# A change to a kernel

A Trainium2 kernel in raw Bass. Each change is traced through the code before it is run; then its result is given, and at the end why.

## The inputs

From the reference program:

~~~python
D_MODEL = 2048
BATCH = 1
SEQ = 256
DEPTH = 1
MEM_LEN = 256
EPS = 1e-6
D_FF = 5504
MLA_HEADS = 8
MLA_NOPE = 128
MLA_ROPE = 64
MLA_QK = MLA_NOPE + MLA_ROPE
MLA_V = 128
MLA_Q_RANK = 512
MLA_KV_RANK = 256
ROPE_BASE = 10000.0
Q_BLOCK = 128
HG_HEADS = 8
HG_DK = 128
HG_DV = 128
HG_CHUNK = 64
MLA_WIDTH = MLA_HEADS * MLA_V
HG_WIDTH = HG_HEADS * HG_DV
MIX_WIDTH = MLA_WIDTH + HG_WIDTH
HG_KW = HG_HEADS * HG_DK
IN_SIZES = (MLA_Q_RANK, MLA_KV_RANK, MLA_ROPE, HG_KW, HG_KW, HG_WIDTH, HG_WIDTH)
IN_COLS = int(sum(IN_SIZES))
IN_SPLITS = [int(v) for v in np.cumsum(IN_SIZES)[:-1]]
MEM_HEADS = 4
MEM_HD = 128
MEM_WIDTH = MEM_HEADS * MEM_HD
kernel_name = "hymba_mla_hgrn2_macaron_layer"
~~~

The reference program's inputs, by name, type and shape:

~~~text
x: float32 [1, 256, 2048]
mem: float32 [1, 256, 2048]
positions: int32 [1, 256]
ffn1_norm: float32 [1, 2048]
ffn1_w_gate: float32 [1, 2048, 5504]
ffn1_w_up: float32 [1, 2048, 5504]
ffn1_w_down: float32 [1, 5504, 2048]
mix_norm: float32 [1, 2048]
w_in: float32 [1, 2048, 4928]
mla_q_a_norm: float32 [1, 512]
mla_w_q_up: float32 [1, 512, 1536]
mla_kv_a_norm: float32 [1, 256]
mla_w_kv_up: float32 [1, 256, 2048]
mla_q_norm: float32 [1, 192]
mla_k_norm: float32 [1, 192]
mla_out_norm: float32 [1, 1024]
hg_lb_logits: float32 [2, 1024]
hg_out_norm: float32 [1, 128]
w_out: float32 [1, 2048, 2048]
xattn_norm: float32 [1, 2048]
mem_norm: float32 [1, 2048]
xattn_w_q: float32 [1, 2048, 512]
xattn_w_kv: float32 [1, 2048, 1024]
xattn_q_norm: float32 [1, 128]
xattn_k_norm: float32 [1, 128]
xattn_w_o: float32 [1, 512, 2048]
ffn2_norm: float32 [1, 2048]
ffn2_w_gate: float32 [1, 2048, 5504]
ffn2_w_up: float32 [1, 2048, 5504]
ffn2_w_down: float32 [1, 5504, 2048]
~~~

## The kernel

This version passes the check below. Parts that the changes do not touch are left out, as marked.

~~~python
from contextlib import ExitStack
from dataclasses import dataclass, field
import numpy as np
import concourse.bass as bass
from concourse import mybir
F32 = mybir.dt.float32
F32R = mybir.dt.float32r
I32 = mybir.dt.int32
U8 = mybir.dt.uint8
ALU = mybir.AluOpType
ACT = mybir.ActivationFunctionType
AX = mybir.AxisListType.X
P = 128
NW = 512
# ... lines 15 to 18 left out
RH = 32
HALF = P // 2
LEVELS = 8
# ... lines 22 to 28 left out
        self.eng, self.sem, self.n = eng, sem, 0
# ... lines 30 to 32 left out
    def wait(self):
        if self.n:
            self.eng.wait_ge(self.sem, self.n)
# ... lines 36 to 50 left out
class Duo:
    f: int
    up: bool
    half: int
    block: int
    width: int
    units: list
    plains: list
    raws: list = field(default_factory=list)
    firsts: list = field(default_factory=list)
    seconds: list = field(default_factory=list)
    def place(self, c):
        for n in range(max(len(self.units), len(self.plains))):
            if n < len(self.units):
                self.raws.append(c)
                c += 2
            if n < len(self.plains):
                self.firsts.append(c)
                c += 1
        for n in range(len(self.plains)):
            self.seconds.append(c)
            c += 1
        self.end = c
        return c
# ... lines 75 to 80 left out
def layer(nc, a, out):
    SEQ, D = a["x"].shape[1:]
    MEM = a["mem"].shape[1]
    FF = a["ffn1_w_gate"].shape[2]
    TT, MT = SEQ // P, MEM // P
    KD, DB = D // P, D // NW
    FT, FA = FF // P, 24
    HALVES = ((0, FA), (FA, FT - FA))
    ROPE = 2 * RH
    QR = a["mla_q_a_norm"].shape[1] // P
    KR = a["mla_kv_a_norm"].shape[1] // P
    QK = a["mla_q_norm"].shape[1]
    AH = a["mla_w_q_up"].shape[2] // QK
    HG = a["hg_lb_logits"].shape[1] // P
    HH = HG // 2
# ... lines 96 to 98 left out
    with ctx:
        def sb(name, shape, dt=F32):
            return ctx.enter_context(nc.sbuf_tensor(name, shape, dt))
        def sem(name):
            return ctx.enter_context(nc.semaphore(name))
# ... lines 104 to 109 left out
        one = sb("one", [P, 1])
        cs = sb("cos_sin", [P, 2, TT, RH])
        pe_gain = sb("pe_gain", [P, 2, ROPE])
        bound = sb("bound", [P, 2, HG])
        sums = sb("sums", [P, 82])
        rsq = sb("rsq", [P, 82])
        half = sb("minus_half", [P, 16])
        smax = sb("score_max", [P, 4, 4])
        ssum = sb("score_sum", [P, 4, 4])
        srec = sb("score_rec", [P, 4, 4])
        KB = 1024
        ring = -(-nc.sbuf_base // 64) * 64
# ... lines 122 to 132 stand in the diff
        def at(name, kb, shape, dt=F32):
            n = 4
            for v in shape[1:]:
                n *= v
            assert kb * KB + n <= slab_bytes, name
            return nc.alloc_sbuf_tensor_at(name, shape, dt, offset=base + int(kb * KB))
        hT_hi = at("hT_hi", 0, [P, KD, SEQ], F32R)
# ... lines 140 to 142 left out
        q_pe = at("q_pe", 28, [P, TT, AH, ROPE])
        probT = at("probT", 0, [P, 2, 6 * P])
        A0 = 32
        actT_hi = at("actT_hi", A0, [P, FA, SEQ], F32R)
# ... lines 147 to 159 stand in the diff
        qxT = at("qxT", A0 + 8, [P, 4, SEQ])
        lfT = at("lfT", A0 + 12, [P, 4, SEQ])
        wave = at("wave", A0 + 16, [P, 2, 4 * SEQ])
        AT = at("AT", A0 + 24, [P, HG, 3, P])
# ... lines 164 to 187 left out
        xqT = at("xqT", A0 + 24, [P, XH, SEQ])
        x_probT = at("x_probT", A0 + 28, [P, 2, TT, 4 * P])
# ... lines 190 to 202 stand in the diff
        tr = ctx.enter_context(nc.psum_tensor("tr", [P, 2, NW], F32))
        small = ctx.enter_context(nc.psum_tensor("small", [P, 2, NW], F32))
        loaded = [sem(f"raw_loaded{s}") for s in range(RAW)]
        hi_done = sem("hi_done")
        lo_done = sem("lo_done")
        slot_used = sem("slot_used")
        acc_taken = [sem("acc_taken0"), sem("acc_taken1")]
        tr_ready = [sem("tr_ready0"), sem("tr_ready1")]
        tr_taken = [sem("tr_taken0"), sem("tr_taken1")]
        t_hi = sem("turned_hi")
# ... lines 213 to 219 stand in the diff
        x_hi, x_lo = sem("x_turned_hi"), sem("x_turned_lo")
        memT_in = sem("memT_in")
        m_hi, m_lo = sem("mem_turned_hi"), sem("mem_turned_lo")
        out_done = sem("out_done")
        named = {}
        def ev(name):
            if name not in named:
                named[name] = sem(name)
            return named[name]
# ... lines 229 to 231 left out
        col, N_ROWS = {}, 0
# ... lines 233 to 246 left out
        slots, blocks, groups, splits, fills = {}, {}, {}, {}, {}
# ... lines 248 to 251 left out
        DUOS, FIRST, LAST, NAMES = [], {}, {}, {1: "x1", 2: "x4"}
        def number_ffn(f):
            number(slots, (f, "up", 0), 8)
            number(blocks, (f, "up", 0), 2)
# ... lines 256 to 262 stand in the diff
            LAST[f] = len(DUOS) - 1
            c = slots[f, "up", 0] + 8
            for duo in DUOS[FIRST[f]:]:
                number(slots, (f, duo.up, duo.half, duo.block), duo.place(c) - c)
# ... lines 267 to 316 left out
        for duo in DUOS:
            for r in duo.raws:
                fetches[r], fetches[r + 1] = 2 if duo.up else 1, 0
        M = slots["mix"]
        def landed(c):
# ... lines 322 to 328 stand in the diff
            return (f - 1) * (H_SUMS + sum(A_SUMS))
        def sums_number(m, n):
            return sums_before(DUOS[m].f) + H_SUMS + sum(A_SUMS[:DUOS[m].half]) + n
        def turns_in(d):
            return not (d.up and d.half == 1 and d.block == 0) and (d.up or d.block == 0)
        def turns_of(m):
            return sum(turns_in(d) for d in DUOS[:m])
        def turned_block(m):
            d = DUOS[m]
            b = d.block - 1 if d.up else -(-HALVES[d.half][1] // 4) - 1
            return b, min(4, HALVES[d.half][1] - 4 * b)
        def up_number(m):
# ... lines 341 to 352 stand in the diff
        ENTRY = {"x2": ("x_in", "mix_norm"), "x3": ("x_out", "xattn_norm"), "x4": ("x_o", "ffn2_norm")}
        LAST_BLOCK = {"x3": blocks["w_out"] + DB - 1, "x4": blocks["w_o"] + DB - 1}
        MIX_WIDTH = {n: NW for n in MIX}
        MIX_WIDTH["ckv"] = KR * P + ROPE
# ... lines 357 to 361 left out
        block = ctx.enter_context(nc.Block())
        @block.sync
        def _(sp):
# ... lines 365 to 372 left out
            def load_duos(f):
                wg, wu, wd = (a[f"ffn{f}_w_{n}"][0] for n in ("gate", "up", "down"))
                for m in range(FIRST[f], LAST[f] + 1):
                    d = DUOS[m]
                    f0 = HALVES[d.half][0]
                    def load_unit(c, k):
# ... lines 379 to 384 left out
                        else:
                            dst = raw[:, c % RAW, :].rearrange("p (k n) -> p k n", k=2)
                            sp.dma_start(dst, rows_of(wd, f0 + k, 2, slice(2 * d.block * NW, 2 * (d.block + 1) * NW))).then_inc(loaded[c % RAW], 16)
                    def load_plain(c, side, k, tiles):
# ... lines 389 to 391 left out
                        else:
                            j = 2 * d.block + side
                            load(c, 0, rows_of(wd, f0 + k, tiles, slice(j * NW, (j + 1) * NW)), tiles, NW)
                    for n, (k, tiles) in enumerate(d.plains):
                        if n < len(d.units):
# ... lines 397 to 412 stand in the diff
                    sp.dma_start(xT[:, k:k + n, :], a["x_turned"][:, k:k + n, :]).then_inc(done, 16)
                for k in range(4):
                    if k:
                        x_tiles(k, 1, xT_in[k])
                    sp.dma_start(raw[:, 0, k * NW:(k + 1) * NW], wg[k * P:(k + 1) * P, 0:NW]).then_inc(first_in[k], 16)
                x_tiles(4, 4, xT_in[4])
                sp.wait_ge(first_in[1], 16)
                for b, done in enumerate((first_in[4], loaded[1])):
                    dst = raw[:, 1, 2 * b * NW:2 * (b + 1) * NW].rearrange("p (k n) -> p k n", k=2)
                    sp.dma_start(dst, rows_of(wg, 4 + 2 * b, 2, slice(0, NW))).then_inc(done, 16)
                for s in range(2, 4):
                    sp.wait_ge(xT_in[2 + s], 16)
                    x_tiles(4 * s, 4, xT_in[3 + s])
                    load(s, 0, rows_of(wg, 4 * s, 4, slice(0, NW)), 4, NW)
                for s in range(2):
                    sp.wait_ge(loaded[2 + s], 16)
                    load(4 + s, 0, rows_of(wu, 4 * s, 4, slice(0, NW)), 4, NW)
                for t in range(TT):
                    sp.dma_start(x[:, t, :], a["x"][0, t * P:(t + 1) * P, :]).then_inc(x_in, 16)
# ... lines 432 to 449 stand in the diff
                for s in range(4):
                    load(M + 4 * b + s, 0, rows_of(a["w_in"][0], 4 * s, 4, slice(starts[n], starts[n] + MIX_WIDTH[n])), 4, MIX_WIDTH[n])
# ... lines 452 to 471 left out
            last = len(DUOS) - 1
# ... lines 473 to 563 left out
        def _(act):
            done = Done(act, act_done)
            flat_stage = stage[:].rearrange("p a b -> p (a b)")
            def hi(c, rep, tiles, width):
                c += rep
                for i, (k0, k1) in enumerate(halves(tiles)):
                    if c == 1 and i == 0:
                        act.wait_ge(first_in[4], 16)
                    else:
                        act.wait_ge(loaded[c % RAW], landed(c))
                    if c >= SPLIT:
                        act.wait_ge(slot_used, 2 * (c - SPLIT) + i + 1)
                    nc.scalar.activation(piece(w_hi, c % SPLIT, k0, k1, width), piece(raw, c % RAW, k0, k1, width), ACT.Copy).then_inc(hi_done, 1)
            def turned_hi(dst, tile0, g, rep, gain=None, tiles=4, same=False):
                for b in range(2):
                    m0, n = b * -(-tiles // 2), (-(-tiles // 2), tiles // 2)[b]
                    act.wait_ge(tr_ready[b], g + rep + 1)
                    if gain is None or same:
                        ins = nc.scalar.activation(dst[:, bass.ds(tile0 + m0, n), :], tr[:, b, 0:n * SEQ].rearrange("p (k t) -> p k t", k=n),
                                                   ACT.Copy, scale=1.0 if gain is None else gains[:, gain:gain + 1])
                    else:
                        for m in range(n):
                            k = tile0 + m0 + m
                            ins = nc.scalar.activation(dst[:, k, :], tr[:, b, m * SEQ:(m + 1) * SEQ], ACT.Copy,
                                                       scale=gains[:, gain + k:gain + k + 1])
                    ins.then_inc(t_hi, 1)
# ... lines 590 to 609 left out
            def entry(name, s):
                key, gain = ENTRY[name]
                if s == 2:
                    turned_hi(hT_hi, 4 * (DB - 1), groups[key] + DB - 1, 0, gain=col[gain])
                if s == 3:
                    if name == "x2":
                        act.wait_ge(ev("second_taken"), TT * (LAST[1] + 1))
                    else:
# ... lines 618 to 635 stand in the diff
            def hi_raw(c, width):
                act.wait_ge(loaded[c % RAW], landed(c))
                for i, (k0, k1) in enumerate(RAW_PARTS):
                    act.wait_ge(slot_used, 2 * (c - SPLIT) + i + 1)
                    nc.scalar.activation(piece(w_hi, c % SPLIT, k0, k1, width), piece(raw, c % RAW, k0, k1, width), ACT.Copy).then_inc(hi_done, 1)
            def hi_made(c, n, width):
                for i, (k0, k1) in enumerate(MADE_PARTS):
                    act.wait_ge(ev("combined"), 2 * n + i + 1)
                    act.wait_ge(slot_used, 2 * (c - SPLIT) + i + 1)
                    nc.scalar.activation(piece(w_hi, c % SPLIT, k0, k1, width), piece(raw, c % RAW, k0, k1, width), ACT.Copy).then_inc(hi_done, 1)
            def turn_round_hi(m, r):
# ... lines 647 to 655 stand in the diff
                act.wait_ge(slot_used, 2 * (DUOS[m].raws[-1] + 2))
                if DUOS[m].up and turns_in(DUOS[m]):
                    act.wait_ge(ev("nat_done"), turns_of(m) + 1)
                nc.scalar.activation(gate[:, 0, 0:width], PARTS[0][:, 0:width], ACT.Copy).then_inc(ev("first_part"), 1)
            def duos(f):
# ... lines 661 to 663 left out
                for m in range(m0, LAST[f] + 1):
# ... lines 665 to 677 left out
                    for n, (k, tiles) in enumerate(d.plains):
# ... lines 679 to 683 left out
                        hi(d.seconds[n], 0, tiles, w)
                        if n == 0 and u1 == len(d.plains):
                            first_part(m, w)
# ... lines 687 to 701 stand in the diff
                for s in range(7):
                    if f == 1 and s < 4:
# ... lines 704 to 709 left out
                        entry(name, s)
                if f == 1:
# ... lines 712 to 718 stand in the diff
                for t in range(TT):
                    ins = nc.scalar.activation(gate[:, t, :], acc[:, B % 2, t, :], ACT.Silu, scale=cols(rsq, name, t, 1))
                ins.then_inc(acc_taken[B % 2], 1)
            def first_slots(s):
                for k in range(4):
                    if s == 0:
# ... lines 725 to 727 left out
                        nc.scalar.activation(w_hi[:, 0, k * NW:(k + 1) * NW], raw[:, 0, k * NW:(k + 1) * NW], ACT.Copy).then_inc(first_hi, 1)
# ... lines 729 to 736 left out
            def x_turned(k):
                nc.scalar.activation(hT_hi[:, k, :], xT[:, k, :], ACT.Copy,
                                     scale=gains[:, col["ffn1_norm"] + k:col["ffn1_norm"] + k + 1]).then_inc(x_hi, 1)
            def mem_turned(q):
                act.wait_ge(memT_in, 16)
# ... lines 742 to 750 stand in the diff
            nc.scalar.dma_start(xT[:, 0, :], a["x_turned"][:, 0, :]).then_inc(xT_in[0], 16)
            act.wait_ge(pool_done, 1)
            nc.scalar.activation(ssum[:, 0, 0:1], half[:, 0:1], ACT.Copy)
            act.wait_ge(gains_in, 16)
            first_pair(1)
            duos(1)
            def mixer(m):
                if m == 0:
# ... lines 759 to 764 stand in the diff
                    kind, h = n[:2], n[-1]
                    if b == 0:
# ... lines 767 to 773 left out
                    if n in ("cq", "ckv"):
                        act.wait_ge(acc_taken[(blocks["mix"] + b) % 2], (blocks["mix"] + b) // 2 + 1)
                        src = gate if n == "cq" else ckv_nat[:, :, 0:KR * P]
# ... lines 777 to 953 left out
            def x_prob_turned(p):
                for t in range(TT):
                    act.wait_ge(tr_ready[t], groups["x_prob"] + p + 1)
                    nc.scalar.activation(x_probT[:, p, t, :], tr[:, t, :], ACT.Copy).then_inc(tr_taken[t], 1)
# ... lines 958 to 961 left out
            act.wait_ge(slot_used, 2 * (slots["mem_v"] + 4))
            nc.scalar.activation(memv[:, 0, :], acc[:, blocks["mem_v"] % 2, 0, :], ACT.Copy, scale=cols(rsq, "mem", 0, 1)).then_inc(ev("memv_taken"), 1)
            x_prob_turned(1)
            hi(slots["w_o"] + 1, 0, 4, NW)
# ... lines 966 to 973 stand in the diff
            first_pair(2)
            duos(2)
        @block.vector
        def _(dve):
# ... lines 978 to 986 left out
            def turned_lo(dst_hi, dst, tile0, g, rep, h, hrep, gain=None, tiles=4, same=False):
                for b in range(2):
                    m0, n = b * -(-tiles // 2), (-(-tiles // 2), tiles // 2)[b]
                    dve.wait_ge(t_hi, 2 * h + b + 1 + 2 * hrep)
                    at_, src = bass.ds(tile0 + m0, n), tr[:, b, 0:n * SEQ].rearrange("p (k t) -> p k t", k=n)
# ... lines 992 to 1008 left out
            def entry(name, s, c):
                key, gain = ENTRY[name]
                if s == 1 and name == "x2":
                    take_second(LAST[1])
                elif s == 1:
# ... lines 1014 to 1029 stand in the diff
                dve.wait_ge(slot_used, 2 * (c + 1 - RAW + 1))
                v.tensor_tensor(made[:, 0:2, :], b[:, 1:4:2, :], b[:, 0:2, :], ALU.subtract).then_inc(ev("combined"), 1)
                dve.wait_ge(ev("combined"), 2 * n + 1)
                done(v.tensor_tensor(made[:, 2, :], b[:, 3, :], made[:, 0, :], ALU.subtract))
                done.wait()
                v.tensor_tensor(made[:, 3, :], b[:, 2, :], made[:, 2, :], ALU.subtract).then_inc(ev("combined"), 1)
# ... lines 1036 to 1056 left out
                        v.tensor_tensor(nat[:, t, 0:w], acc[:, 1 - GB[d.f], t, 0:w], nat[:, t, 0:w], ALU.add).then_inc(ev("second_taken"), 1)
                    else:
                        at_ = slice((2 * d.block + 1) * NW, (2 * d.block + 2) * NW)
                        v.scalar_tensor_tensor(x[:, t, at_], acc[:, 1 - GB[d.f], t, :], 0.5, x[:, t, at_], ALU.mult, ALU.add).then_inc(ev("second_taken"), 1)
# ... lines 1061 to 1096 left out
            def duos(f):
# ... lines 1098 to 1102 left out
                for m in range(m0, LAST[f] + 1):
# ... lines 1104 to 1132 left out
                    for n, (k, tiles) in enumerate(d.plains):
                        if n == 2:
                            if not d.up:
                                add_parts(m)
                            take_first(m)
# ... lines 1138 to 1160 stand in the diff
                for s in range(8):
                    if f == 1 and s < 4:
# ... lines 1163 to 1166 left out
                        entry(name, s, c)
                    if s == 5:
# ... lines 1169 to 1178 stand in the diff
                    if s == 0:
                        dve.wait_ge(first_hi, k + 1)
                        v.tensor_tensor(w_lo[:, 0, k * NW:(k + 1) * NW], raw[:, 0, k * NW:(k + 1) * NW],
                                        w_hi[:, 0, k * NW:(k + 1) * NW].bitcast(F32), ALU.subtract).then_inc(first_lo, 1)
                if s == 0:
                    dve.wait_ge(first_lo, 4)
                    dve.sem_inc(lo_done, 2)
# ... lines 1186 to 1198 left out
            def memory_keys(s):
                k = memk_nat[:].rearrange("p t (h c) -> p (t h) c", h=XH)
                sq = memk[:].rearrange("p t (h c) -> p (t h) c", h=XH)
                if s == 2:
# ... lines 1203 to 1205 left out
                    v.tensor_reduce(cols(sums, "memk"), sq, AX, ALU.add).then_inc(ev("sums_memk"), 1)
                if s == 3:
# ... lines 1208 to 1219 stand in the diff
                    for t in range(TT):
                        done(v.tensor_scalar(ang[:, k, t * RH:(t + 1) * RH], freq[:], pos_f[:, t:t + 1], None, ALU.mult))
                done.wait()
                for k in range(2):
                    done(v.tensor_scalar(turns[:, k, :], ang[:, k, :], 1.0 / TWO_PI, 0.25 * k, ALU.mult, ALU.add))
                for shift in (ROUND, -ROUND):
                    done.wait()
                    done(v.tensor_scalar(turns[:], turns[:], shift, None, ALU.add))
                done.wait()
                for n, part in enumerate((PI_1, PI_2, PI_3)):
                    done(v.scalar_tensor_tensor(rest[:], turns[:], -part, ang[:] if n == 0 else rest[:], ALU.mult, ALU.add))
                    done.wait()
                done(v.tensor_scalar(rest[:, 1, :], rest[:, 1, :], TWO_PI / 4, None, ALU.add))
                done.wait()
                v.tensor_scalar(rest[:], rest[:], 3.1415925, -3.1415925, ALU.min, ALU.max).then_inc(ev("angles"), 1)
            def lower_bound():
                dve.wait_ge(ev("lb_exp"), 1)
                done(v.tensor_tensor(lbt[:, 5, :], lbt[:, 3, :], lbt[:, 4, :], ALU.add))
                done.wait()
                done(v.reciprocal(lbt[:, 0, :], lbt[:, 5, :]))
                done.wait()
                done(v.tensor_tensor(bound[:, 0, :], lbt[:, 3, :], lbt[:, 0, :], ALU.mult))
                done.wait()
                done(v.tensor_scalar(bound[:, 1, :], bound[:, 0, :], -1.0, 1.0, ALU.mult, ALU.add))
# ... lines 1244 to 1258 left out
            def step_take(k):
                h, l = divmod(k, STEPS)
                for b in range(2):
                    dve.wait_ge(small_ready[b], fills["steps"] + k + 1)
                    src = small[:, b, :].rearrange("p (h t) -> p h t", h=HH)
# ... lines 1264 to 1272 left out
                    else:
                        ins = v.tensor_copy(AT[:, h * HH + 2 * b:h * HH + 2 * b + 2, 2, :], src[:, 0:2, :])
                    ins.then_inc(small_taken[b], 1)
            def mixer(m):
                if m == 0:
# ... lines 1278 to 1283 stand in the diff
                            dve.wait_ge(tr_ready[b], groups[f"hf{h}"] + 1)
                            for i in range(2):
# ... lines 1286 to 1544 left out
        def _(pe):
# ... lines 1546 to 1582 left out
            def product(dst, lhs_hi, lhs_lo, c, k, width, first, last):
                wh = w_hi[:, c % SPLIT, k * NW:k * NW + width]
                wl = w_lo[:, c % RAW, k * NW:k * NW + width]
                mm(dst, lhs_hi, wh, start=first, stop=False)
                mm(dst, lhs_lo, wh, start=False, stop=False)
                return mm(dst, lhs_hi, wl, start=False, stop=last)
            def turn_round(m, r):
# ... lines 1590 to 1594 left out
                if m == FIRST[2] and r == 0:
                    pe.wait_ge(tr_taken[0], groups["x_o"] + DB)
# ... lines 1597 to 1601 left out
            def unit(m, n, middle=None):
                d = DUOS[m]
                c, k, w = d.raws[n], d.units[n], d.width
# ... lines 1605 to 1611 stand in the diff
                if first:
                    pe.wait_ge(ev("sums_split"), sums_before(d.f) + H_SUMS if d.up else sums_number(m, 0) + A_SUMS[d.half])
                    if after:
                        pe.wait_ge(ev("parts_taken"), m)
                    elif d.f == 2:
                        for t in range(TT):
                            pe.wait_ge(small_taken[t], fills["xattn"] + XH)
                        pe.wait_ge(tr_taken[1], groups["x_o"] + DB)
                pe.wait_ge(lo_done, 2 * c + 1)
                product(P1, *A11, c, 0, w, first, last).then_inc(slot_used, 1)
                if first:
                    if after:
                        pe.wait_ge(ev("first_taken"), TT * m)
                    else:
# ... lines 1626 to 1648 stand in the diff
                hi_, lo_ = (hT_hi, hT_lo) if d.up else (actT_hi, actT_lo)
                last, mid = n == len(d.plains) - 1, (tiles + 1) // 2
                for kk in range(tiles):
                    if kk in (0, mid):
                        pe.wait_ge(lo_done, 2 * c + (kk == mid) + 1)
# ... lines 1654 to 1682 left out
            def duos(f):
                for m in range(FIRST[f], LAST[f] + 1):
                    d, turns = DUOS[m], turns_in(DUOS[m])
# ... lines 1686 to 1715 left out
            def first_pair(f):
                c, B0 = slots[f, "up", 0], blocks[f, "up", 0]
                for b in range(2):
                    free(B0 + b)
                    for s in range(4):
                        pieces = None
                        if f == 1 and b == 0:
                            pe.wait_ge(x_lo, 4 * s + 1 if s == 0 else 4 * s + 4)
                            pieces = first_piece if s == 0 else None
# ... lines 1725 to 1755 left out
            def mixer(m):
                if m < 4:
                    entry("x2", m)
                if m % 4 == 0 and m:
                    b = m // 4 - 1
                    n = MIX[b] if b < len(MIX) else ""
                    if n in groups:
                        stands(blocks["mix"] + b)
                        src, tiles = {"hf": (gate, 4), "hq": (nat, 4), "cq": (gate, QR), "ck": (ckv_nat, KR)}[n[:2]]
# ... lines 1765 to 1990 left out
def constants():
    s, t = np.arange(P)[:, None], np.arange(P)[None, :]
    level_mask = np.zeros((P, LEVELS, P), np.int32)
# ... lines 1994 to 1996 left out
    causal = np.zeros((P, 2 * P), np.float32)
    causal[:, P:] = np.where(t <= s, 0.0, -1e30)
    freq = np.float32(10000.0) ** (-np.arange(RH, dtype=np.float32) / np.float32(RH))
# ... lines 2000 to 2030 left out
~~~

## The check

Each version is built for the chip and then run in the instruction-level simulator with its race detector on. The run must end, and the outputs must be finite and agree with the reference within bounds. A version can fail by a data race, a semaphore race, a deadlock, NaN or inf, wrong values, a read of memory that it has not written, or a refusal by the build. The simulator fills memory that was never written with NaN and refuses most reads of bytes that still belong to an earlier tile.

## Change 1, to the kernel above

~~~diff
--- before.py
+++ after.py
@@ -122,11 +122,8 @@
         sb("ring_fence", [P, (RAW * 8 * KB + ring - nc.sbuf_base) // 4])
         raw = nc.alloc_sbuf_tensor_at("w_raw", [P, RAW, 4 * NW], F32, offset=ring)
         w_lo = nc.alloc_sbuf_tensor_at("w_lo", [P, RAW, 4 * NW], F32R, offset=ring)
-        late = -(-nc.sbuf_base // 64) * 64
-        sb("late_fence", [P, (2 * KB + late - nc.sbuf_base) // 4])
-        level_mask = nc.alloc_sbuf_tensor_at("level_mask", [P, LEVELS, P], U8, offset=late)
-        causal = nc.alloc_sbuf_tensor_at("causal", [P, SEQ], F32, offset=late + KB)
-        flat_1 = nc.alloc_sbuf_tensor_at("flat_1", [P, 2, SEQ], F32, offset=late)
+        level_mask = sb("level_mask", [P, LEVELS, P], U8)
+        causal = sb("causal", [P, SEQ])
         slab_bytes = 106 * KB + 512
         base = -(-nc.sbuf_base // 64) * 64
         sb("slab_fence", [P, (slab_bytes + base - nc.sbuf_base) // 4])
@@ -147,13 +144,13 @@
         actT_lo = at("actT_lo", A0 + 24, [P, FA, SEQ], F32R)
         xT = at("xT_raw", A0, [P, KD, SEQ])
         mem_nat = at("mem_nat", A0 + 32, [P, MT, D])
-        pos_i = at("pos_i", A0 + 17, [P, TT], I32)
-        pos_f = at("pos_f", A0 + 17.0625, [P, TT])
-        freq = at("freq", A0 + 17.125, [P, RH])
-        ang = at("ang", A0 + 17.5, [P, 2, TT * RH])
-        turns = at("turns", A0 + 18, [P, 2, TT * RH])
-        rest = at("rest", A0 + 18.5, [P, 2, TT * RH])
-        lbt = at("lbt", A0 + 19, [P, 6, HG])
+        pos_i = at("pos_i", A0 + 52, [P, TT], I32)
+        pos_f = at("pos_f", A0 + 52.0625, [P, TT])
+        freq = at("freq", A0 + 52.125, [P, RH])
+        ang = at("ang", A0 + 52.5, [P, 2, TT * RH])
+        turns = at("turns", A0 + 53, [P, 2, TT * RH])
+        rest = at("rest", A0 + 53.5, [P, 2, TT * RH])
+        lbt = at("lbt", A0 + 54, [P, 6, HG])
         mask_i = at("mask_i", A0 + 48, [P, LEVELS, P], I32)
         bT = at("bT", A0, [P, 4, SEQ])
         kxT = at("kxT", A0 + 4, [P, 4, SEQ])
@@ -190,13 +187,14 @@
         xo = at("xo", A0 + 36, [P, TT, XH * P])
         xoT_hi = at("xoT_hi", A0 + 40, [P, XH, SEQ], F32R)
         xoT_lo = at("xoT_lo", A0 + 44, [P, XH, SEQ], F32R)
-        hS_hi = at("hS_hi", A0 + 48, [P, 2, 4, P], F32R)
-        hS_lo = at("hS_lo", A0 + 52, [P, 2, 4, P], F32R)
-        hS_sum = at("hS_sum", A0 + 52, [P, 2, 4, P])
-        aS_hi = at("aS_hi", A0 + 56, [P, 4, 4, P], F32R)
-        aS_lo = at("aS_lo", A0 + 64, [P, 4, 4, P], F32R)
-        aS_sum = at("aS_sum", A0 + 64, [P, 4, 4, P])
-        flat = [at("flat_0", A0 + 72, [P, 2, SEQ]), flat_1]
+        hS_hi = at("hS_hi", A0 + 48, [P, 3, 4, P], F32R)
+        hS_lo = at("hS_lo", A0 + 54, [P, 3, 4, P], F32R)
+        hS_sum = at("hS_sum", A0 + 54, [P, 3, 4, P])
+        aS_hi = at("aS_hi", A0 + 60, [P, 4, 3, P], F32R)
+        aS_lo = at("aS_lo", A0 + 66, [P, 4, 3, P], F32R)
+        aS_sum = at("aS_sum", A0 + 66, [P, 4, 3, P])
+        actT_sum = at("actT_sum", A0 + 24, [P, FA, SEQ])
+        flat = [at("flat_0", A0 + 20, [P, 2, SEQ]), at("flat_1", A0 + 22, [P, 2, SEQ]), at("flat_2", A0 + 72, [P, 2, SEQ])]
         memk_nat = at("memk_nat", A0 + 48, [P, MT, XH * P])
         memk = at("memk", A0 + 52, [P, MT, XH * P])
         acc = ctx.enter_context(nc.psum_tensor("acc", [P, 2, TT, NW], F32))
@@ -213,7 +211,7 @@
         small_ready = [sem("small_ready0"), sem("small_ready1")]
         small_taken = [sem("small_taken0"), sem("small_taken1")]
         dve_done, act_done, pool_done = sem("dve_done"), sem("act_done"), sem("pool_done")
-        gains_in, ident_in, const_in, masks_in, x_in, mem_in = sem("gains_in"), sem("ident_in"), sem("const_in"), sem("masks_in"), sem("x_in"), sem("mem_in")
+        gains_in, ident_in, const_in, x_in, mem_in = sem("gains_in"), sem("ident_in"), sem("const_in"), sem("x_in"), sem("mem_in")
         xT_in = [sem(f"xT_in{k}") for k in range(4 + 3)]
         first_in = [sem(f"first_slot_in{k}") for k in range(4 + 1)]
         first_hi, first_lo = sem("first_slot_hi"), sem("first_slot_lo")
@@ -256,7 +254,7 @@
             FIRST[f] = len(DUOS)
             for h, (f0, tiles) in enumerate(HALVES):
                 for b in range(1 - h, -(-tiles // 4)):
-                    DUOS.append(Duo(f, True, h, b, min(4, tiles - 4 * b) * P, [0, 2], [(4, 4), (8, 4), (12, 4)]))
+                    DUOS.append(Duo(f, True, h, b, min(4, tiles - 4 * b) * P, [0, 2, 4], [(6, 4), (10, 3), (13, 3)]))
                 for j in range(DB // 2):
                     DUOS.append(Duo(f, False, h, j, NW, *(([0, 2, 4, 6], [(8, 4), (12, 4), (16, 4), (20, 4)]),
                                                           ([0, 2, 4], [(6, 4), (10, 3), (13, 3), (16, 3)]))[h]))
@@ -322,7 +320,7 @@
             return 16 * sum(fetches[c % RAW:c + 1:RAW])
         GB = {f: blocks[f, "up", 0] % 2 for f in (1, 2)}
         PARTS = [small[:, 0, :], small[:, 1, :], tr[:, 1, :]]
-        H_SUMS, A_SUMS = 2, (4, 3)
+        H_SUMS, A_SUMS = 3, (4, 3)
         def unit_number(m, n):
             return sum(len(d.raws) for d in DUOS[:m]) + n
         def sums_before(f):
@@ -341,12 +339,7 @@
             return sum(d.up for d in DUOS[:m])
         def new_sums(m):
             d = DUOS[m]
-            if not turns_in(d):
-                return []
-            b = turned_block(m)[0]
-            return [2 * b + r for r in flat_rounds(b, d.half)]
-        def flat_rounds(b, half):
-            return [r for r in range(2) if 2 * b + r < A_SUMS[half]]
+            return [d.block - 1] if d.up and 0 < d.block <= A_SUMS[d.half] else []
         FILL_ORDER = ([0, 1, 2, 4], [3, 5, 6, 7])
         LAST_PIECES = [(0, D - NW, D), (1, D - NW, D - NW // 2), (1, D - NW // 2, D)]
         QUERY_HEADS = [(0, 2), (2, 5), (5, AH)]
@@ -397,16 +390,21 @@
                             load_unit(d.raws[n], d.units[n])
                         load_plain(d.firsts[n], 0, k, tiles)
                         if f == 1 and d.half == 1 and not d.up and d.block == 0 and n == 2:
-                            load_masks(m)
+                            load_constants(m)
                     for n, (k, tiles) in enumerate(d.plains):
                         load_plain(d.seconds[n], 1, k, tiles)
                         if m == 0 and n < MT:
                             sp.dma_start(mem_nat[:, n, :], a["mem"][0, n * P:(n + 1) * P, :]).then_inc(mem_in, 16)
-            def load_masks(m):
+            def load_constants(m):
                 sp.wait_ge(slot_used, 2 * DUOS[m - 1].end)
-                sp.wait_ge(ev("sums_made"), sums_before(2))
-                sp.dma_start(mask_i[:], a["level_mask"]).then_inc(masks_in, 16)
-                sp.dma_start(causal[:], a["causal"]).then_inc(masks_in, 16)
+                sp.dma_start(mask_i[:], a["level_mask"]).then_inc(const_in, 16)
+                sp.dma_start(causal[:], a["causal"]).then_inc(const_in, 16)
+                sp.dma_start(freq[:], a["freq"]).then_inc(const_in, 16)
+                with nc.allow_non_contiguous_dma(reason="one position for each partition"):
+                    for t in range(TT):
+                        sp.dma_start(pos_i[:, t:t + 1], a["positions"][0, t * P:(t + 1) * P].rearrange("(p o) -> p o", o=1)).then_inc(const_in, 16)
+                for n, name in enumerate(("mla_q_norm", "mla_k_norm")):
+                    sp.dma_start(pe_gain[:, n, :], a[name][0:1, P:QK].broadcast_to([P, ROPE])).then_inc(const_in, 16)
             wg, wu = a["ffn1_w_gate"][0], a["ffn1_w_up"][0]
             def load_first():
                 def x_tiles(k, n, done):
@@ -432,18 +430,10 @@
                 for s in range(2, 4):
                     load(4 + s, 0, rows_of(wu, 4 * s, 4, slice(0, NW)), 4, NW)
                 sp.dma_start(ident[:], a["ident"]).then_inc(ident_in, 16)
-                load_constants()
             def load_memT():
                 for b in range(2):
                     sp.wait_ge(tr_ready[b], groups["cat_mla"] + 2)
                 sp.dma_start(memT[:], a["mem_turned"]).then_inc(memT_in, 16)
-            def load_constants():
-                sp.dma_start(freq[:], a["freq"]).then_inc(const_in, 16)
-                with nc.allow_non_contiguous_dma(reason="one position for each partition"):
-                    for t in range(TT):
-                        sp.dma_start(pos_i[:, t:t + 1], a["positions"][0, t * P:(t + 1) * P].rearrange("(p o) -> p o", o=1)).then_inc(const_in, 16)
-                for n, name in enumerate(("mla_q_norm", "mla_k_norm")):
-                    sp.dma_start(pe_gain[:, n, :], a[name][0:1, P:QK].broadcast_to([P, ROPE])).then_inc(const_in, 16)
             load_first()
             load_duos(1)
             for b, n in enumerate(MIX):
@@ -618,18 +608,23 @@
                         B = LAST_BLOCK[name]
                         act.wait_ge(acc_taken[B % 2], B // 2 + 1)
                     square_sums(name, x)
-            def sums_hi(dst, src, n):
+            def sums_hi(n, pieces):
                 act.wait_ge(ev("sums_made"), n + 1)
-                nc.scalar.activation(dst, src, ACT.Copy).then_inc(ev("sums_hi"), 1)
+                for dst, src in pieces:
+                    ins = nc.scalar.activation(dst, src, ACT.Copy)
+                ins.then_inc(ev("sums_hi"), 1)
             def flat_x():
-                for b in range(2):
-                    act.wait_ge(tr_ready[b], groups["x_o"] + 1)
+                for n in range(H_SUMS):
+                    act.wait_ge(tr_ready[n % 2], groups["x_o"] + n // 2 + 1)
                     for m in range(2):
-                        k = 2 * b + m
-                        nc.scalar.activation(flat[b][:, m, :], tr[:, b, m * SEQ:(m + 1) * SEQ], ACT.Copy,
+                        k = 2 * n + m
+                        nc.scalar.activation(flat[n][:, m, :], tr[:, n % 2, m * SEQ:(m + 1) * SEQ], ACT.Copy,
                                              scale=gains[:, col["ffn2_norm"] + k:col["ffn2_norm"] + k + 1])
+                    if n % 2:
+                        turned_hi(hT_hi, 4 * (n // 2), groups["x_o"] + n // 2, 0, gain=col["ffn2_norm"])
+                        hi(slots["w_o"] + 3, 0, 4, NW)
             def flat_first():
-                for k in range(4):
+                for k in range(2 * H_SUMS):
                     ins = nc.scalar.activation(flat[k // 2][:, k % 2, :], xT[:, k, :], ACT.Copy,
                                                scale=gains[:, col["ffn1_norm"] + k:col["ffn1_norm"] + k + 1])
                 ins.then_inc(ev("flat_first"), 1)
@@ -647,9 +642,10 @@
                 d, (b, tiles) = DUOS[m], turned_block(m)
                 n = min(2, tiles - 2 * r)
                 act.wait_ge(ev("turn_ready"), 2 * turns_of(m) + r + 1)
-                if r in flat_rounds(b, d.half):
-                    act.wait_ge(ev("sums_made"), sums_number(m, 2 * (b - 1) + r) + 1 if b else sums_number(m, 0))
-                    nc.scalar.activation(flat[r][:].rearrange("p k t -> p (k t)"), tr[:, 0, :], ACT.Copy)
+                v = 2 * b + r
+                if v < A_SUMS[d.half]:
+                    act.wait_ge(ev("sums_made"), sums_number(m, max(0, v - 2)))
+                    nc.scalar.activation(flat[v % 3][:].rearrange("p k t -> p (k t)"), tr[:, 0, :], ACT.Copy)
                 nc.scalar.activation(actT_hi[:, 4 * b + 2 * r:4 * b + 2 * r + n, :], tr[:, 0, 0:n * SEQ].rearrange("p (k t) -> p k t", k=n),
                                      ACT.Copy).then_inc(ev("turn_hi"), 1)
             def first_part(m, width):
@@ -687,15 +683,13 @@
                         if f == 1 and m == 1 and n == 0:
                             act.wait_ge(mem_in, 16 * MT)
                             square_sums("mem", mem_nat)
-                        if f == 1 and m == 2 and n == 0:
-                            bound_and_angles()
                         if m == LAST[1] and n in (1, 2):
                             turned_hi(hT_hi, 4 * (n - 1), groups["x_in"] + n - 1, 0, gain=col["mix_norm"])
                     if m < LAST[f]:
                         e = DUOS[m + 1]
                         hi_raw(e.raws[0], e.width)
                         for v in new_sums(m):
-                            sums_hi(aS_hi[:, v], aS_sum[:, v], sums_number(m, v))
+                            sums_hi(sums_number(m, v), [(aS_hi[:, v], aS_sum[:, v]), (actT_hi[:, 2 * v, P:SEQ], actT_sum[:, 2 * v, P:SEQ])])
                         hi_made(e.raws[0] + 1, u0 + u1, e.width)
             def first_pair(f):
                 c, name, B = slots[f, "up", 0], NAMES[f], blocks[f, "up", 0]
@@ -712,7 +706,7 @@
                     act.wait_ge(x_in, 16 * TT)
                     square_sums("x1", x)
                 for n in range(H_SUMS):
-                    sums_hi(hS_hi[:, n], hS_sum[:, n], sums_before(f) + n)
+                    sums_hi(sums_before(f) + n, [(hS_hi[:, n], hS_sum[:, n])])
                 hi(c + 7, 0, 4, NW)
                 act.wait_ge(ev("rsq_" + name), 1)
                 act.wait_ge(slot_used, 2 * (c + 4))
@@ -742,9 +736,10 @@
                 for c in range(4 * q, 4 * q + 4):
                     nc.scalar.activation(mT_hi[:, c, :], memT[:, c, :], ACT.Copy,
                                          scale=gains[:, col["mem_norm"] + c:col["mem_norm"] + c + 1]).then_inc(m_hi, 1)
-            def bound_and_angles():
+            def bound_exps():
                 act.wait_ge(ev("lb_shifted"), 1)
                 nc.scalar.activation(lbt[:, 3:5, :], lbt[:, 1:3, :], ACT.Exp).then_inc(ev("lb_exp"), 1)
+            def angles():
                 act.wait_ge(ev("angles"), 1)
                 nc.scalar.activation(cs[:].rearrange("p k t f -> p k (t f)"), rest[:], ACT.Sin).then_inc(ev("cos_sin"), 1)
             nc.scalar.dma_start(gains[:, 0:N_ROWS], a["gain_columns"]).then_inc(gains_in, 16)
@@ -759,6 +754,10 @@
                     turned_hi(hT_hi, 8, groups["x_in"] + 2, 0, gain=col["mix_norm"])
                 if m < 4:
                     entry("x2", m)
+                if m == 4:
+                    bound_exps()
+                if m == 10:
+                    angles()
                 if m >= 5 and (m - 5) % 4 == 0 and (m - 5) // 4 < len(MIX):
                     b = (m - 5) // 4
                     n = MIX[b]
@@ -966,8 +965,6 @@
             turned_hi(xoT_hi, 0, groups["xo"], 0)
             hi(slots["w_o"] + 2, 0, 4, NW)
             flat_x()
-            turned_hi(hT_hi, 0, groups["x_o"], 0, gain=col["ffn2_norm"])
-            hi(slots["w_o"] + 3, 0, 4, NW)
             turned_hi(hT_hi, 4, groups["x_o"] + 1, 0, gain=col["ffn2_norm"])
             hi(slots[2, "up", 0], 0, 4, NW)
             turned_hi(hT_hi, 8, groups["x_o"] + 2, 0, gain=col["ffn2_norm"])
@@ -1014,16 +1011,18 @@
                     add_block(LAST_BLOCK[name], c, DB - 1, 1.0)
                 if s == 2:
                     turned_lo(hT_hi, hT_lo, 4 * (DB - 1), groups[key] + DB - 1, 0, splits[key] + DB - 1, 0, gain=col[gain])
-            def token_sums(dst, src):
-                done(v.tensor_tensor(dst[:, 0, :], src[:, 0, P:SEQ], src[:, 1, P:SEQ], ALU.add))
-                done(v.tensor_tensor(dst[:, 2, :], src[:, 0, 0:P], src[:, 0, P:SEQ], ALU.subtract))
+            def token_sums(s1, rest, src):
+                done(v.tensor_tensor(s1, src[:, 0, P:SEQ], src[:, 1, P:SEQ], ALU.add))
+                done(v.tensor_tensor(rest[1], src[:, 0, 0:P], src[:, 0, P:SEQ], ALU.subtract))
                 done.wait()
-                done(v.tensor_tensor(dst[:, 1, :], dst[:, 0, :], src[:, 0, 0:P], ALU.subtract))
+                done(v.tensor_tensor(rest[0], s1, src[:, 0, 0:P], ALU.subtract))
                 done.wait()
-                v.tensor_tensor(dst[:, 3, :], src[:, 1, 0:P], dst[:, 1, :], ALU.subtract).then_inc(ev("sums_made"), 1)
-            def sums_lo(dst, src, part, n):
+                v.tensor_tensor(rest[2], src[:, 1, 0:P], rest[0], ALU.subtract).then_inc(ev("sums_made"), 1)
+            def sums_lo(n, pieces):
                 dve.wait_ge(ev("sums_hi"), n + 1)
-                v.tensor_tensor(dst, src, part.bitcast(F32), ALU.subtract).then_inc(ev("sums_split"), 1)
+                for dst, src, part in pieces:
+                    ins = v.tensor_tensor(dst, src, part.bitcast(F32), ALU.subtract)
+                ins.then_inc(ev("sums_split"), 1)
             def combine(c, n, width):
                 b, made = raw[:, c % RAW, :].rearrange("p (k n) -> p k n", k=4)[:, :, 0:width], raw[:, (c + 1) % RAW, :].rearrange("p (k n) -> p k n", k=4)[:, :, 0:width]
                 dve.wait_ge(loaded[c % RAW], landed(c))
@@ -1138,23 +1137,17 @@
                         lo_parts(d.seconds[n], PLAIN_PARTS[tiles], w)
                         if n == 0 and u1 == len(d.plains):
                             take_parts(m)
-                        if f == 1 and m == 1 and n == 1:
-                            angles()
-                        if f == 1 and m == 2 and n == 1:
-                            lower_bound()
-                        if m == LAST[1] - 1 and n == 3:
-                            dve.wait_ge(masks_in, 32)
-                            v.tensor_copy(level_mask[:], mask_i[:])
                         if m == LAST[1] and n in (1, 2):
                             turned_lo(hT_hi, hT_lo, 4 * (n - 1), groups["x_in"] + n - 1, 0, splits["x_in"] + n - 1, 0, gain=col["mix_norm"])
                     if m < LAST[f]:
                         e = DUOS[m + 1]
                         combine(e.raws[0], u0 + u1, e.width)
                         for n in new_sums(m):
-                            token_sums(aS_sum[:, n], flat[n % 2])
+                            token_sums(actT_sum[:, 2 * n, P:SEQ], [aS_sum[:, n, i, :] for i in range(3)], flat[n % 3])
                         lo_parts(e.raws[0], RAW_PARTS, e.width, u0 + u1)
                         for n in new_sums(m):
-                            sums_lo(aS_lo[:, n], aS_sum[:, n], aS_hi[:, n], sums_number(m, n))
+                            sums_lo(sums_number(m, n), [(aS_lo[:, n], aS_sum[:, n], aS_hi[:, n]),
+                                                        (actT_lo[:, 2 * n, P:SEQ], actT_sum[:, 2 * n, P:SEQ], actT_hi[:, 2 * n, P:SEQ])])
                         lo_parts(e.raws[0] + 1, MADE_PARTS, e.width)
             def first_pair(f):
                 c, name = slots[f, "up", 0], NAMES[f]
@@ -1169,10 +1162,10 @@
                         if f == 1:
                             dve.wait_ge(ev("flat_first"), 1)
                         for n in range(H_SUMS):
-                            token_sums(hS_sum[:, n], flat[n])
+                            token_sums(hS_sum[:, n, 0, :], [hS_sum[:, n, i, :] for i in range(1, 4)], flat[n])
                     if s == 6:
                         for n in range(H_SUMS):
-                            sums_lo(hS_lo[:, n], hS_sum[:, n], hS_hi[:, n], sums_before(f) + n)
+                            sums_lo(sums_before(f) + n, [(hS_lo[:, n], hS_sum[:, n], hS_hi[:, n])])
             def first_slots(s):
                 for k in range(4):
                     x_turned(4 * s + k)
@@ -1208,12 +1201,14 @@
                     dve.wait_ge(ev("rsq_memk"), 1)
                     dve.wait_ge(ev("sums_memk"), 1)
                     v.tensor_tensor(sq, k, over(cols(rsq, "memk"), P), ALU.mult).then_inc(ev("memk"), 1)
-            def angles():
+            def bound_shifted():
                 L = gains[:, col["hg_lb_logits"]:col["hg_lb_logits"] + 2 * HG].rearrange("p (l h) -> p l h", l=2)
                 done(v.tensor_tensor(lbt[:, 0, :], L[:, 0, :], L[:, 1, :], ALU.max))
                 done.wait()
                 v.tensor_tensor(lbt[:, 1:3, :], L, under(lbt[:, 0, :], 2), ALU.subtract).then_inc(ev("lb_shifted"), 1)
-                dve.wait_ge(const_in, 16 * (1 + TT + 2))
+            def angles():
+                dve.wait_ge(const_in, 16 * (3 + TT + 2))
+                done(v.tensor_copy(level_mask[:], mask_i[:]))
                 done(v.tensor_copy(pos_f[:], pos_i[:]))
                 done.wait()
                 for k in range(2):
@@ -1278,6 +1273,12 @@
                     turned_lo(hT_hi, hT_lo, 8, groups["x_in"] + 2, 0, splits["x_in"] + 2, 0, gain=col["mix_norm"])
                 if m < 4:
                     entry("x2", m, M)
+                if m == 3:
+                    bound_shifted()
+                if m == 5:
+                    lower_bound()
+                if m == 9:
+                    angles()
                 for h, m0 in ((0, 6), (1, 26)):
                     if m == m0:
                         for b in range(2):
@@ -1605,7 +1606,8 @@
                 hi_, lo_ = (hT_hi, hT_lo) if d.up else (actT_hi, actT_lo)
                 s_hi, s_lo = (hS_hi, hS_lo) if d.up else (aS_hi, aS_lo)
                 A11, A12, A22 = ([p[:, k + i, t * P:(t + 1) * P] for p in (hi_, lo_)] for i, t in ((0, 0), (1, 0), (1, 1)))
-                S1, S2, S3, S4 = ([p[:, n, i, :] for p in (s_hi, s_lo)] for i in range(4))
+                S2, S3, S4 = ([p[:, n, i + d.up, :] for p in (s_hi, s_lo)] for i in range(3))
+                S1 = [p[:, n, 0, :] for p in (s_hi, s_lo)] if d.up else [p[:, k, P:SEQ] for p in (actT_hi, actT_lo)]
                 P1, P6, P7 = (p[:, 0:w] for p in PARTS)
                 first, last = n == 0, n == len(d.raws) - 1
                 b0, g, after = blocks[d.f, "up", 0], GB[d.f], m > FIRST[d.f]
@@ -1626,23 +1628,26 @@
                         pe.wait_ge(acc_taken[g], b0 // 2 + 1)
                 pe.wait_ge(lo_done, 2 * c + 2)
                 product(acc[:, g, 0, 0:w], *A12, c, 2, w, first, False)
-                if first:
+                if not first:
+                    product(acc[:, 1 - g, 0, 0:w], *S4, c, 3, w, first, False).then_inc(slot_used, 1)
+                    if middle is not None:
+                        middle()
+                pe.wait_ge(lo_done, 2 * c + 3)
+                product(P7, *S3, c + 1, 1, w, first, last)
+                if not first:
+                    product(acc[:, 1 - g, 1, 0:w], *S1, c + 1, 0, w, first, last).then_inc(slot_used, 1)
+                pe.wait_ge(lo_done, 2 * c + 4)
+                product(P6, *S2, c + 1, 2, w, first, last)
+                ins = product(acc[:, g, 1, 0:w], *A22, c + 1, 3, w, first, False)
+                if not first:
+                    ins.then_inc(slot_used, 1)
+                else:
                     if after:
-                        pe.wait_ge(ev("second_taken"), TT * (m - 1) + 1)
+                        pe.wait_ge(ev("second_taken"), TT * m)
                     else:
                         pe.wait_ge(acc_taken[1 - g], (b0 + 1) // 2 + 1)
-                product(acc[:, 1 - g, 0, 0:w], *S4, c, 3, w, first, False).then_inc(slot_used, 1)
-                if middle is not None:
-                    middle()
-                c += 1
-                pe.wait_ge(lo_done, 2 * c + 1)
-                product(P7, *S3, c, 1, w, first, last)
-                if first and after:
-                    pe.wait_ge(ev("second_taken"), TT * m)
-                product(acc[:, 1 - g, 1, 0:w], *S1, c, 0, w, first, last).then_inc(slot_used, 1)
-                pe.wait_ge(lo_done, 2 * c + 2)
-                product(P6, *S2, c, 2, w, first, last)
-                product(acc[:, g, 1, 0:w], *A22, c, 3, w, first, False).then_inc(slot_used, 1)
+                    product(acc[:, 1 - g, 0, 0:w], *S4, c, 3, w, first, False).then_inc(slot_used, 1)
+                    product(acc[:, 1 - g, 1, 0:w], *S1, c + 1, 0, w, first, last).then_inc(slot_used, 2)
             def plain(m, side, n, middle=None):
                 d = DUOS[m]
                 c, (k0, tiles), w = (d.firsts, d.seconds)[side][n], d.plains[n], d.width
~~~

### Trace

1. The hunks in order.
 - Memory: `level_mask` (1024 B) and `causal` (1024 B) leave the 2 KiB `late_fence`. Angle and `lbt` scratch moves from A0+17..20 to A0+52..55. `hS_*` grows to three sums, `aS_*` shrinks to three parts. `actT_sum` aliases `actT_lo`. `flat` becomes three buffers.
 - Semaphores and plan: `masks_in` goes; up duos get units [0, 2, 4]; `H_SUMS` = 3; `new_sums` yields at most one sum per up duo.
 - SP: `load_masks` and the early constants merge into one late `load_constants` on `const_in`.
 - ACT: `sums_hi` takes pieces; `flat_x`, `flat_first` and `turn_round_hi` use three flats; `bound_exps` and `angles` move to mixer 4 and 10.
 - DVE: `token_sums` and `sums_lo` take pieces; bounds and angles move to mixer 3, 5, 9.
 - PE: S1 operand choice, and a new product order for the first unit.

2. Space. The fence held 2 KiB and the two `sb` tensors hold 2 KiB, so there is no growth. In the slab: `hS_hi` 80..86, `hS_lo` 86..92, `aS_hi` 92..98, `aS_lo` 98..104, `flat_2` 104..106, under 106.5 KiB. The `at` assertion holds.

3. Duo shape. Units cover tiles 0..5 and plains (6,4), (10,3), (13,3) cover 6..15: sixteen tiles. `place` gives raws c, c+3, c+6, firsts c+2, c+5, c+8, seconds c+9..c+11, end c+12. Tile groups of 3 already occur in the second down half.

 Is `u1 == len(d.plains)` upset by 3 == 3? `u1` is assigned in left-out lines. If it counts units, ACT now calls `first_part` after `hi(d.seconds[0], ...)` and DVE calls `take_parts` after `lo_parts(d.seconds[0], ...)`, the path that the 4-and-4 down duos take. `first_part` waits `2 * (DUOS[m].raws[-1] + 2)`, which PE reaches before the seconds. No cycle shows.

4. Flats against `actT_hi`. `flat_0` is A0+20..22, tiles 20 and 21; `flat_1` is tiles 22 and 23.
 - Half 0, block 1: v = 0, 1 fill flats 0, 1, and the duo ends with sum 0. Block 2: v = 2 fills flat 2; v = 3 fills flat 0 after `sums_number(m, 1)`, meaning sum 0 has been made. Sums 1, 2, 3 follow at blocks 2, 3, 4 from flats 1, 2, 0.
 - Tiles 20..23 are written by the turn of block 5, in the first down duo. ACT's own `sums_hi` for sum 3 at the end of block 4 waited for `sums_made`, after the last flat read. Closed.
 - Half 1 has 19 tiles, so it never writes 20..23. Its flat writes follow `turn_ready`, raised by PE after the half-0 down products; MATMULs complete in order per the Trainium skill's page TensorE: Matmul & The Clock Gate. Closed.
 - In FFN1's start `xT` covers A0..A0+16, so `flat_first` does not overlap its source.

5. Does storing S1 over tile 2v, tokens P:SEQ, lose data still needed? The unit reads tile k tokens 0:P and both halves of tile k+1; A21 enters only through the sums, such as S1 = A21 + A22. Down units are 0, 2, 4, 6 (or 0, 2, 4), exactly the even tiles replaced for v = 0..3 (0..2); no plain reads them. `token_sums` takes its source from `flat`, not `actT`. Tiles 0, 2, 4, 6 lie in A0+24..32, clear of `mem_nat` at A0+32. The chain is `sums_made`, ACT writes `actT_hi`, `sums_hi`, DVE subtracts in place, `sums_split`; PE waits for `sums_number(m, 0) + A_SUMS[d.half]` before the first down unit. Closed.

6. Indices. Formerly parts 0..3 were S1..S4. Now `rest[0]`, `rest[1]`, `rest[2]` are S2, S3, S4. PE reads `i + d.up`: 1..3 for `hS`, 0..2 for `aS`. Matching. Counts: `H_SUMS` 3 + 4 + 3 per FFN, and `new_sums` gives blocks 1..4 and 1..3, the same 7.

7. PE's first unit. Old increments of `slot_used` were 1+1+1+1; new ones are P1 +1, S4 +1, S1 +2, again 4. At 2c+1 only piece 0 of slot c is released and P1 has used it. At 2c+2, A12 and S4 are both done. At 2c+4 all four made pieces have been read. Later units keep the old order.
 - PSUM: P1, P6, P7 and the four `acc` slices each own a bank, so each `start=first` clears only its own accumulation. Reordering groups across banks changes no sum.
 - An increment of 2 on a matmul: the code shows `dve.sem_inc(lo_done, 2)`, but no printed instruction carried `then_inc(..., 2)`. The skill overview says compute semaphores increment by 1, and another page says they can. A refusal is possible but not shown.

8. Can the delayed release hang? PE now waits `second_taken` ≥ TT·m with `slot_used` at 2c+1; formerly the second of these takes could wait until 2c+2. The old S4 already needed take t = 0 at count 2c+1. The takes are the `t` iterations of one function. DVE has made lo for c and c+1 at the end of the previous duo. Only work between the two takes that needs 2c+2 could hang, and the printed body shows none.
 - `middle()` is skipped when `first`. The PE call is left out. A turn there needs `nat`, which is not finished before the previous duo's `second_taken`; in a duo with such a turn the old code's separate wait for TT·m after `middle` would then have been redundant, which suggests that n = 0 passes none. Not proved.

9. Constants. `load_constants` waits `2 * DUOS[m - 1].end`, the last up duo of FFN1, so PE's `hS` reads at A0+48..60 are over. DMAs: mask, causal, freq, two positions, two norms = 7; DVE waits 16·7 = 112, the full total on that semaphore. Closed. `causal` no longer overlaps a flat, so dropping its `sums_made` wait is sound.
 - The chain is `lb_shifted` at DVE mixer 3, ACT mixer 4, DVE mixer 5; then DVE mixer 9, ACT mixer 10. Each waiter follows its producer. Do mixer buffers overwrite A0+48..55 before mixer 9? Printed ones end at A0+36 (`AT`); lines 164 to 187 are left out. Consumers of `bound`, `cs` and `level_mask` are mostly left out too.

10. `flat_x`. n = 0, 1 wait for group 0 in both banks; then group 0 is turned and `w_o` + 3 is made as before; n = 2 waits `tr_ready[0]` for group 1, which holds tiles 4 and 5. The turn of group 1 follows on ACT, so DVE cannot free the bank before `flat_2` has read it. Closed. `flat_first` now also reads `xT` tiles 4 and 5, which arrive with `xT_in[4]`; its call is left out. If it stood at slot 0 it would read early. DVE needs the result only at s = 5.

11. Weighing. No printed line gives a certain fault. The residual risks are the place of the `flat_first` call (a race), hidden mixer buffers over the moved scratch (overwritten data), and the dropped `middle` (a hang). The riskiest new access is S1 written over `actT_lo` and `actT_hi`, closed by PE's `sums_split` wait and by units alone reading those tiles. The forecast is that the version passes.

Verdict before the run: it passes the check (chance of passing: 71 in 100).

### Result

The version failed with a data race.

~~~text
RaceCondition: Single-core race (core 0)
READ(bound) without proper synchronization with prior op WRITE(bound) which is DVE instruction #791, but this READ is only synchronized with DVE instructions through #790.
Prior Instruction I-6214 : DVE TensorScalarPtr wait:S[dve_done]>=138 out=[dt.float32@bound_set+8:[[16, 128], [1, 8]]] in=[dt.float32@bound_set:[[16, 128], [1, 8]], -1, 1] op0=AluOpType.mult reverse0=False op1=AluOpType.add reverse1=False apply_transpose=False is_tensor_scalar_addr=False is_scalar_tensor_tensor=False is_tensor_tensor_scan=False negate_second_output=False  update:S[dve_done]++1
Current Instruction I-6220 : DVE TensorScalarPtr wait:S[tr_ready0]>=5 out=[dt.float32@bT_69_set:[[1024, 128], [1, 256]]] in=[dt.float32@tr_set:[[1024, 128], [1, 256]], dt.float32@bound_set+8:[[16, 128], [1, 1]], dt.float32@bound_set:[[16, 128], [1, 1]]] op0=AluOpType.mult reverse0=False op1=AluOpType.add reverse1=False apply_transpose=False is_tensor_scalar_addr=False is_scalar_tensor_tensor=False is_tensor_tensor_scan=False negate_second_output=False 
~~~

## Trying a fix

The message sets two DVE instructions against each other. The prior one, I-6214, waits `dve_done` >= 138 and writes `bound` at offset 8, which is `bound[:, 1, :]`, the last printed line of `lower_bound`. The current one, I-6220, waits only `tr_ready0` >= 5 and reads both `bound` columns as scalars. Synchronization reaches #790; the write is #791. The wait for 138 covers `bound[:, 0, :]`, but no wait covers the following increment. The change moved `lower_bound()` from the third FFN1 duo, with many later waits, to mixer `m == 5`; the `hf0` turn follows at `m == 6`. Step 9 ordered the producers across engines but not this last write. A repair needs a wait on that completion before any reader. The end of `lower_bound` serves both halves. `angles` waits after its `level_mask` copy and ends on an event, so it lacks this slip.

~~~diff
--- before.py
+++ after.py
@@ -1237,4 +1237,5 @@
                 done.wait()
                 done(v.tensor_scalar(bound[:, 1, :], bound[:, 0, :], -1.0, 1.0, ALU.mult, ALU.add))
+                done.wait()
             v.memset(gate[:, 0, 0:P], 1.0).then_inc(ev("warm_in"), 1)
             dve.wait_ge(gains_in, 16)
~~~

The added wait asks `dve_done` for the count that the write of `bound[:, 1, :]` itself raises, so the `hf0` and `hf1` turns are ordered after it. It adds no increment, no memory and no dependence on another engine, so it cannot form a cycle. What remains is a second fault hidden by the first: a left-out mixer buffer over the moved scratch, or a left-out reader of `level_mask`, `causal` or `cs` that comes too early. Chance of passing: 80 in 100.

The patched version passed the check.

The run confirms that the wait on `dve_done` closes the reported race and that no second fault shows in the check; the patched version was not run on a chip. The patch cures the fault and keeps the whole change. It gives up only letting Vector work issued after `lower_bound()` start before its last write completes. Another place to mend is right after the call at mixer `m == 5`.

## Why change 1 failed

The Trainium skill's page on VectorE gives the rule: the DRAIN does not make a same-engine read-after-write safe, and a `[P,1]` statistic used by the next op as scalar operand was measured stale. That page says one intervening DVE op also removes the stale read, so a chip can be harmed where nothing intervenes. The printed lines do not show whether another DVE op stands between this write and this read.

Before the change, any later `done.wait()` in the FFN1 duos, such as those in `token_sums`, waited for the whole count `self.n`, the bound write included; likely that protected the read.

The trace in hindsight. Step 9 went wrong. It closed the moved bounds with "Each waiter follows its producer", which checked only the DVE and ACT hand-offs, and set the consumers of `bound` aside as mostly left out. The helper's write of `bound[:, 1, :]`, its new call and the loop at `m0` = 6 were all printed. That no wait follows the write is shown only by the message and the context of the patch, and that the loop reads `bound` only by the message, but the closeness called for asking what same-engine wait remained.

Step 11 ranked hidden buffers, `flat_first` and `middle` as the risks and missed this one. The patched version keeps all three as they are, so none fails the check. Step 7's doubt about `then_inc(slot_used, 2)` is likewise settled for the build and simulator only: the patched version keeps that line.

To carry over. When a change moves a helper closer to its consumer on the same VectorE queue, check that the helper's last write is followed by a wait before the first read; the distance in the old place may have supplied it.
